# Low-order score matmuls in differential and MLA attention widened to the full 128-row contraction, with tile buffers rebalanced

A Trainium2 kernel in Tile, reviewed for correctness before it was run.

## The reference

~~~python
import math
import jax, jax.numpy as jnp
from jax import lax
import numpy as np
D_MODEL = 2048
BATCH = 1
SEQ = 256
DEPTH = 1
GRID_W = 64
CTX_LEN = 256
DA_HEADS = 8
DA_HEAD_DIM = 64
DA_V = 2 * DA_HEAD_DIM
MLA_HEADS = 8
MLA_Q_RANK = 512
MLA_KV_RANK = 256
MLA_NOPE = 128
MLA_ROPE = 64
MLA_V = 128
MLA_SCALE = (MLA_NOPE + MLA_ROPE) ** -0.5
ROPE_DIM = 64
ROPE_THETA = 10000.0
FFN_HIDDEN = -(-8 * D_MODEL // (3 * 256)) * 256
Q_BLOCK = 128
EPS = 1e-6
DA_Q_W = DA_HEADS * 2 * DA_HEAD_DIM
DA_K_W = DA_HEADS * 2 * DA_HEAD_DIM
DA_V_W = DA_HEADS * DA_V
_IN_SIZES = (DA_Q_W, DA_K_W, DA_V_W, MLA_Q_RANK, MLA_KV_RANK, MLA_ROPE, D_MODEL, D_MODEL)
_IN_SPLITS = tuple(sum(_IN_SIZES[:i + 1]) for i in range(len(_IN_SIZES) - 1))
IN_W = sum(_IN_SIZES)
kernel_name = "hybrid_diffattn_mla_gated_dit_block"
def _rmsnorm(x, g):
    xf = x.astype(jnp.float32)
    y = xf * lax.rsqrt(jnp.mean(xf * xf, axis=-1, keepdims=True) + EPS)
    return (y * g.astype(jnp.float32)).astype(x.dtype)
def _modulate(h, shift, scale):
    return h * (1 + scale) + shift
def _swiglu(h, w_gate, w_up, w_down):
    return (jax.nn.silu(h @ w_gate) * (h @ w_up)) @ w_down
def _rope_tables(n):
    t = jnp.arange(n, dtype=jnp.int32)
    row = (t // GRID_W).astype(jnp.float32)
    col = (t % GRID_W).astype(jnp.float32)
    nf = ROPE_DIM // 4
    inv = ROPE_THETA ** (-jnp.arange(nf, dtype=jnp.float32) / nf)
    ar = row[:, None] * inv
    ac = col[:, None] * inv
    return (jnp.cos(ar), jnp.sin(ar), jnp.cos(ac), jnp.sin(ac))
def _rope_half(x, cos, sin):
    x1, x2 = jnp.split(x.astype(jnp.float32), 2, axis=-1)
    c = cos[None, :, None, :]
    s = sin[None, :, None, :]
    return jnp.concatenate([x1 * c - x2 * s, x2 * c + x1 * s], axis=-1)
def _axial_rope(x, tabs):
    cr, sr, cc, sc = tabs
    xr, xc = jnp.split(x, 2, axis=-1)
    return jnp.concatenate([_rope_half(xr, cr, sr), _rope_half(xc, cc, sc)], axis=-1).astype(x.dtype)
def _sweep_queries(q, block_fn):
    b, n, h, d = q.shape
    nb = n // Q_BLOCK
    qb = q.reshape(b, nb, Q_BLOCK, h, d).transpose(1, 0, 2, 3, 4)
    out = lax.map(block_fn, qb)
    return out.transpose(1, 0, 2, 3, 4).reshape(b, n, out.shape[3], out.shape[4])
def _diff_attend(q, k, v, lam):
    s = jnp.einsum("bqhd,bkhd->bhqk", q, k, preferred_element_type=jnp.float32) * (DA_HEAD_DIM ** -0.5)
    p = jax.nn.softmax(s, axis=-1)
    b, hh, nq, nk = p.shape
    p = p.reshape(b, hh // 2, 2, nq, nk)
    a = p[:, :, 0] - lam * p[:, :, 1]
    return jnp.einsum("bhqk,bkhd->bqhd", a.astype(v.dtype), v)
def _softmax_attend(q, k, v, scale):
    s = jnp.einsum("bqhd,bkhd->bhqk", q, k, preferred_element_type=jnp.float32) * scale
    p = jax.nn.softmax(s, axis=-1)
    return jnp.einsum("bhqk,bkhd->bqhd", p.astype(v.dtype), v)
def _project(h, w_in, mla_q_g, mla_kv_g, w_uq, w_ukv, tabs):
    b, n, _ = h.shape
    z = h @ w_in
    dq, dk, dv, cq, ckv, kr, ga, gb = jnp.split(z, _IN_SPLITS, axis=-1)
    dq = dq.reshape(b, n, 2 * DA_HEADS, DA_HEAD_DIM)
    dk = dk.reshape(b, n, 2 * DA_HEADS, DA_HEAD_DIM)
    dv = dv.reshape(b, n, DA_HEADS, DA_V)
    q = (_rmsnorm(cq, mla_q_g) @ w_uq).reshape(b, n, MLA_HEADS, MLA_NOPE + MLA_ROPE)
    kv = (_rmsnorm(ckv, mla_kv_g) @ w_ukv).reshape(b, n, MLA_HEADS, MLA_NOPE + MLA_V)
    q_nope, q_rope = jnp.split(q, [MLA_NOPE], axis=-1)
    k_nope, mv = jnp.split(kv, [MLA_NOPE], axis=-1)
    k_rope = kr[:, :, None, :]
    if tabs is not None:
        dq = _axial_rope(dq, tabs)
        dk = _axial_rope(dk, tabs)
        q_rope = _axial_rope(q_rope, tabs)
        k_rope = _axial_rope(k_rope, tabs)
    mq = jnp.concatenate([q_nope, q_rope], axis=-1)
    mk = jnp.concatenate([k_nope, jnp.broadcast_to(k_rope, (b, n, MLA_HEADS, MLA_ROPE))], axis=-1)
    return dq, dk, dv, mq, mk, mv, ga, gb
def _merge(o_da, o_mla, ga, gb, da_g, lam_init, w_o_da, w_o_mla, w_out):
    b, n = o_da.shape[:2]
    o_da = _rmsnorm(o_da, da_g) * (1.0 - lam_init)
    y_a = o_da.reshape(b, n, DA_HEADS * DA_V) @ w_o_da
    y_b = o_mla.reshape(b, n, MLA_HEADS * MLA_V) @ w_o_mla
    return (jax.nn.sigmoid(ga) * y_a + jax.nn.sigmoid(gb) * y_b) @ w_out
def setup_inputs(seed: int = 0) -> dict:
    key = jax.random.key(seed)
    ks = jax.random.split(key, 22)
    f32 = jnp.float32
    def w(k, shape, fan_in):
        return jax.random.normal(k, shape, f32) * fan_in ** -0.5
    def gain(k, shape):
        return 1.0 + 0.02 * jax.random.normal(k, shape, f32)
    return {
        "x": jax.random.normal(ks[0], (BATCH, SEQ, D_MODEL), f32),
        "c": jax.random.normal(ks[1], (BATCH, D_MODEL), f32),
        "ctx": jax.random.normal(ks[2], (BATCH, CTX_LEN, D_MODEL), f32),
        "c_ctx": jax.random.normal(ks[3], (D_MODEL,), f32),
        "w_ada": w(ks[4], (DEPTH, D_MODEL, 6 * D_MODEL), D_MODEL),
        "b_ada": 0.01 * jax.random.normal(ks[5], (DEPTH, 6 * D_MODEL), f32),
        "norm1_g": gain(ks[6], (DEPTH, D_MODEL)),
        "norm2_g": gain(ks[7], (DEPTH, D_MODEL)),
        "w_in": w(ks[8], (DEPTH, D_MODEL, IN_W), D_MODEL),
        "da_lambda": 0.1 * jax.random.normal(ks[9], (DEPTH, 4, DA_HEAD_DIM), f32),
        "da_subln_g": gain(ks[10], (DEPTH, DA_V)),
        "mla_q_norm_g": gain(ks[11], (DEPTH, MLA_Q_RANK)),
        "mla_kv_norm_g": gain(ks[12], (DEPTH, MLA_KV_RANK)),
        "w_uq": w(ks[13], (DEPTH, MLA_Q_RANK, MLA_HEADS * (MLA_NOPE + MLA_ROPE)), MLA_Q_RANK),
        "w_ukv": w(ks[14], (DEPTH, MLA_KV_RANK, MLA_HEADS * (MLA_NOPE + MLA_V)), MLA_KV_RANK),
        "w_o_da": w(ks[15], (DEPTH, DA_HEADS * DA_V, D_MODEL), DA_HEADS * DA_V),
        "w_o_mla": w(ks[16], (DEPTH, MLA_HEADS * MLA_V, D_MODEL), MLA_HEADS * MLA_V),
        "w_out": w(ks[17], (DEPTH, D_MODEL, D_MODEL), D_MODEL),
        "w_ffn_gate": w(ks[18], (DEPTH, D_MODEL, FFN_HIDDEN), D_MODEL),
        "w_ffn_up": w(ks[19], (DEPTH, D_MODEL, FFN_HIDDEN), D_MODEL),
        "w_ffn_down": w(ks[20], (DEPTH, FFN_HIDDEN, D_MODEL), FFN_HIDDEN),
        "final_norm_g": gain(ks[21], (D_MODEL,)),
    }
def reference(x, c, ctx, c_ctx, w_ada, b_ada, norm1_g, norm2_g, w_in, da_lambda, da_subln_g,
              mla_q_norm_g, mla_kv_norm_g, w_uq, w_ukv, w_o_da, w_o_mla, w_out,
              w_ffn_gate, w_ffn_up, w_ffn_down, final_norm_g):
    n = x.shape[1]
    tabs = _rope_tables(n)
    for i in range(DEPTH):
        last = i == DEPTH - 1
        lam_init = 0.8 - 0.6 * math.exp(-0.3 * i)
        lp = da_lambda[i].astype(jnp.float32)
        lam = jnp.exp(jnp.sum(lp[0] * lp[1])) - jnp.exp(jnp.sum(lp[2] * lp[3])) + lam_init
        mod = (jax.nn.silu(c) @ w_ada[i] + b_ada[i])[:, None, :]
        mod_c = jax.nn.silu(c_ctx) @ w_ada[i] + b_ada[i]
        sh1, sc1, g1, sh2, sc2, g2 = jnp.split(mod, 6, axis=-1)
        csh1, csc1, cg1, csh2, csc2, cg2 = jnp.split(mod_c, 6, axis=-1)
        h_lat = _modulate(_rmsnorm(x, norm1_g[i]), sh1, sc1)
        h_ctx = _modulate(_rmsnorm(ctx, norm1_g[i]), csh1, csc1)
        dq, dk, dv, mq, mk, mv, ga, gb = _project(
            h_lat, w_in[i], mla_q_norm_g[i], mla_kv_norm_g[i], w_uq[i], w_ukv[i], tabs)
        cdq, cdk, cdv, cmq, cmk, cmv, cga, cgb = _project(
            h_ctx, w_in[i], mla_q_norm_g[i], mla_kv_norm_g[i], w_uq[i], w_ukv[i], None)
        dk_all = jnp.concatenate([cdk, dk], axis=1)
        dv_all = jnp.concatenate([cdv, dv], axis=1)
        mk_all = jnp.concatenate([cmk, mk], axis=1)
        mv_all = jnp.concatenate([cmv, mv], axis=1)
        o_da = _sweep_queries(dq, lambda qb: _diff_attend(qb, dk_all, dv_all, lam))
        o_mla = _sweep_queries(mq, lambda qb: _softmax_attend(qb, mk_all, mv_all, MLA_SCALE))
        x = x + g1 * _merge(o_da, o_mla, ga, gb, da_subln_g[i], lam_init, w_o_da[i], w_o_mla[i], w_out[i])
        x = x + g2 * _swiglu(_modulate(_rmsnorm(x, norm2_g[i]), sh2, sc2),
                             w_ffn_gate[i], w_ffn_up[i], w_ffn_down[i])
        if not last:
            co_da = _diff_attend(cdq, cdk, cdv, lam)
            co_mla = _softmax_attend(cmq, cmk, cmv, MLA_SCALE)
            ctx = ctx + cg1 * _merge(co_da, co_mla, cga, cgb, da_subln_g[i], lam_init,
                                     w_o_da[i], w_o_mla[i], w_out[i])
            ctx = ctx + cg2 * _swiglu(_modulate(_rmsnorm(ctx, norm2_g[i]), csh2, csc2),
                                      w_ffn_gate[i], w_ffn_up[i], w_ffn_down[i])
    return _rmsnorm(x, final_norm_g)
_drawn_inputs = setup_inputs
def setup_inputs(seed=0):
    import zlib
    import numpy as np
    out = dict(_drawn_inputs(seed))
    spreads = {}
    factors = {'b_ada': 3.789,
     'norm1_g': 8.0,
     'norm2_g': 3.873,
     'da_lambda': 8.0,
     'da_subln_g': 24.118,
     'mla_q_norm_g': 8.0,
     'mla_kv_norm_g': 8.0,
     'final_norm_g': 7.496}
    for name, (base, spread) in spreads.items():
        noise = np.random.default_rng([zlib.crc32(name.encode()), seed]).standard_normal(out[name].shape)
        drawn = base * np.exp(spread * noise) if base else spread * noise
        out[name] = __import__('jax').numpy.asarray(drawn.astype(out[name].dtype))
    for name, factor in factors.items():
        out[name] = (out[name] * factor).astype(out[name].dtype)
    return out
~~~

## The kernel before

This version passed the check below.

~~~python
import math
from contextlib import ExitStack
from itertools import chain
import numpy as np
import concourse.bass as bass
import concourse.tile as tile
from concourse import mybir
from concourse._compat import with_exitstack
F32 = mybir.dt.float32
F32R = mybir.dt.float32r
AF = mybir.ActivationFunctionType
ALU = mybir.AluOpType
AX = mybir.AxisListType
PSUM = bass.MemoryType.PSUM
P = 128
D = 2048
KT = D // P
NTOK = 256
NH = 8
FFN = 5632
FT = FFN // P
EPS = 1e-6
LAM_INIT = 0.8 - 0.6 * math.exp(-0.0)
MLA_SCALE = 192 ** -0.5
DA_SCALE = 64 ** -0.5
ORDER = "k0 k1 q0 q1 a0 a1 k2 q2 a2 a3 k3 q3 a4 a5 a6 a7"
NCONST = 256 + 256
def _consts():
    nf = 16
    inv = (np.float32(10000.0) ** (-np.arange(nf, dtype=np.float32) / np.float32(nf))).astype(np.float32)
    t = np.arange(NTOK)
    row = (t // 64).astype(np.float32)
    col = (t % 64).astype(np.float32)
    out = np.zeros((P, NCONST), np.float32)
    for p in range(P):
        d = p % 64
        ang = (row if d < 32 else col) * inv[d % 16]
        out[p, :256] = np.cos(ang)
        out[p, 256:512] = np.sin(ang) * (-1.0 if d % 32 < 16 else 1.0)
    return out
def _tokens_last(inputs):
    return np.ascontiguousarray(np.concatenate([inputs["x"][0].T, inputs["ctx"][0].T], axis=1))
def _columns(inputs):
    out = np.zeros((P, 352), np.float32)
    at = 0
    for v in (inputs["c"], inputs["c_ctx"], inputs["norm1_g"], inputs["norm2_g"], inputs["mla_kv_norm_g"],
              inputs["mla_q_norm_g"], inputs["da_subln_g"]):
        v = v.reshape(-1, P).T
        out[:, at : at + v.shape[1]] = v
        at += v.shape[1]
    out[:, 128:224] = inputs["b_ada"].reshape(-1, P).T
    out[:, 224:352] = np.eye(P, dtype=np.float32)
    return out
@with_exitstack
def kernel_body(
    ctx: ExitStack,
    tc: tile.TileContext,
    xt, vecs, w_ada, b_ada, w_in, da_lambda, w_uq, w_ukv, w_o_da, w_o_mla, w_out, w_gate, w_up, w_down,
    final_g, consts, out,
):
    nc = tc.nc
    w_ada, w_in, w_uq, w_ukv = w_ada[0], w_in[0], w_uq[0], w_ukv[0]
    w_o_da, w_o_mla, w_out = w_o_da[0], w_o_mla[0], w_out[0]
    w_gate, w_up, w_down = w_gate[0], w_up[0], w_down[0]
    out = out[0]
    def pool(name, bufs=1, space=None, side=None):
        st = ExitStack()
        kw = {}
        if space is not None:
            kw["space"] = space
        if side is not None:
            kw["side"] = side
        pl = st.enter_context(tc.tile_pool(name=name, bufs=bufs, reuse_waits="tile", **kw))
        return pl, st.close
    const, _c0 = pool("const")
    ctx.callback(_c0)
    stream, _c1 = pool("stream")
    ctx.callback(_c1)
    pacc, _c2 = pool("pacc", space=PSUM)
    ctx.callback(_c2)
    def acc(name):
        return pacc.tile([P, 512], F32, tag="acc", name=name, bufs=4)
    def ps_s(name):
        return pacc.tile([P, 512], F32, tag="s", name=name, bufs=2)
    def ps_x(name):
        return pacc.tile([P, 512], F32, tag="x", name=name, bufs=2)
    uid = [0]
    def nm(s):
        uid[0] += 1
        return f"{s}{uid[0]}"
    class Acc:
        def __init__(self, t):
            self.t = t
            self.lead = None
        def mm(self, region, lhsT, rhs, last=False):
            key = id(region)
            if self.lead is None:
                self.lead = key
                nc.tensor.matmul(region, lhsT, rhs, start=True, stop=last)
            else:
                nc.tensor.matmul(region, lhsT, rhs, start=False, stop=last, skip_group_check=key != self.lead)
    def load_w(src, a, n):
        raw = stream.tile([P, 1024], F32, tag="raw", name=nm("raw"), bufs=5)
        v = raw[:, : a * n].rearrange("p (a n) -> p a n", a=a)
        nc.sync.dma_start(out=v, in_=src)
        return v
    def split_w(v, a, n):
        wh = stream.tile([P, 1024], F32R, tag="wh", name=nm("wh"), bufs=3)
        wl = stream.tile([P, 1024], F32R, tag="wl", name=nm("wl"), bufs=3)
        h = wh[:, : a * n].rearrange("p (a n) -> p a n", a=a)
        l = wl[:, : a * n].rearrange("p (a n) -> p a n", a=a)
        nc.scalar.copy(h, v)
        nc.vector.tensor_sub(l, v, h.bitcast(F32))
        return h, l
    def wunit(w, k0, a, c0, n):
        src = w[k0 * P : (k0 + a) * P, c0 : c0 + n].rearrange("(a p) n -> p a n", p=P)
        return split_w(load_w(src, a, n), a, n)
    def group_t(w, c0, n, nkt, acts, name, ups=2, tick=None, stagger=1):
        mt = n // P
        nb = len(acts)
        per = 2 // nb
        banks = [Acc(acc(nm(name))) for _ in range(max(1, mt // per))]
        regs = {}
        for m in range(mt):
            for b in range(nb):
                o = ((m % per) * nb + b) * 256
                regs[m, b] = banks[m // per].t[:, o : o + 256]
        nu = nkt // ups
        def part(u, h, l, ms):
            for k in range(ups):
                for m in ms:
                    for b, (ah, al) in enumerate(acts):
                        banks[m // per].mm(regs[m, b], h[:, k, m * P : (m + 1) * P], ah(u * ups + k))
                        banks[m // per].mm(regs[m, b], h[:, k, m * P : (m + 1) * P], al(u * ups + k))
            for k in range(ups):
                for m in reversed(ms):
                    for b, (ah, al) in reversed(list(enumerate(acts))):
                        banks[m // per].mm(regs[m, b], l[:, k, m * P : (m + 1) * P], ah(u * ups + k),
                                           last=u == nu - 1 and k == ups - 1)
        held = []
        for u in range(nu):
            h, l = wunit(w, u * ups, ups, c0, n)
            if u < nu - stagger:
                part(u, h, l, list(range(mt)))
            else:
                held.append((u, h, l))
            if tick is not None:
                tick()
        for m in range(0, mt, per):
            for u, h, l in held:
                part(u, h, l, list(range(m, min(m + per, mt))))
        return [b.t for b in banks]
    def group_b(w, c0, n, nkt, toks, name, ups=2, tick=None, stagger=0):
        nt = len(toks)
        per = 512 // n
        banks = [Acc(acc(nm(name))) for _ in range(nt // per)]
        regs = [banks[t // per].t[:, (t % per) * n : (t % per) * n + n] for t in range(nt)]
        nu = nkt // ups
        def part(u, h, l, order):
            for k in range(ups):
                kt = u * ups + k
                for t in order:
                    ah, al = toks[t]
                    banks[t // per].mm(regs[t], ah(kt), h[:, k, :])
                    banks[t // per].mm(regs[t], al(kt), h[:, k, :])
            for k in range(ups):
                kt = u * ups + k
                for t in reversed(order):
                    banks[t // per].mm(regs[t], toks[t][0](kt), l[:, k, :],
                                       last=u == nu - 1 and k == ups - 1)
        held = []
        for u in range(nu):
            h, l = wunit(w, u * ups, ups, c0, n)
            if u < nu - stagger:
                part(u, h, l, list(range(nt)))
            else:
                held.append((u, h, l))
            if tick is not None:
                tick()
        for t in range(nt):
            for u, h, l in held:
                part(u, h, l, [t])
        return [b.t for b in banks]
    cols = const.tile([P, 352], F32, name="cols")
    nc.scalar.dma_start(out=cols, in_=vecs)
    cst = const.tile([P, NCONST], F32, name="cst")
    cosT, sinT = cst[:, :256], cst[:, 256:512]
    ident = cols[:, 224:352]
    ones = const.tile([P, P], F32, name="ones")
    nc.vector.memset(ones, 1.0)
    mhalf = const.tile([P, 1], F32, name="mhalf")
    nc.vector.memset(mhalf, -0.5)
    epsc = const.tile([P, 1], F32, name="epsc")
    nc.vector.memset(epsc, EPS)
    silu = nc.scalar.activation(cols[:, :32], cols[:, :32], AF.Silu)
    n1g, n2g = cols[:, 32:48], cols[:, 48:64]
    kvg, qg, subg = cols[:, 64:66], cols[:, 66:70], cols[:, 70:71]
    bcol = cols[:, 128:224]
    nc.vector.tensor_scalar_mul(subg, subg, 1.0 - LAM_INIT)
    b1 = const.tile([P, 16], F32, name="b1")
    nc.vector.tensor_scalar_add(b1, bcol[:, 16:32], 1.0)
    ls = const.tile([P, 4], F32, name="ls")
    setup = stream.tile([P, 1024], F32, tag="wl", name="setup", bufs=3)
    lamb, lj = setup[:, 0:256], setup[:, 512:576]
    nc.scalar.dma_start(
        out=lamb, in_=da_lambda.rearrange("a f d -> (a f d)").partition_broadcast(P))
    for i in range(2):
        nc.vector.tensor_tensor_reduce(
            lj, lamb[:, i * 128 : i * 128 + 64], lamb[:, i * 128 + 64 : i * 128 + 128],
            op0=ALU.mult, op1=ALU.add, scale=1.0, scalar=0.0, accum_out=ls[:, i : i + 1])
    with tc.issue_after(silu.ins):
        nc.scalar.preload_act_table_set("natural_log_exp_and_others")
    nc.scalar.activation(ls[:, 0:2], ls[:, 0:2], AF.Exp)
    nlam = ls[:, 2:3]
    nc.vector.tensor_sub(nlam, ls[:, 1:2], ls[:, 0:1])
    nc.vector.tensor_scalar_add(nlam, nlam, -LAM_INIT)
    right, close_right = pool("right", side="right")
    hl = [right.tile([P, KT, 256], F32R, name=f"hl{i}") for i in range(2)]
    hcp, close_hc = pool("hcp", side="right")
    hc = [hcp.tile([P, KT, 256], F32R, name=f"hc{i}") for i in range(2)]
    xp, close_x = pool("xp", side="right")
    xnT = xp.tile([P, KT, 512], F32, name="xnT")
    c32 = xp.tile([P, KT, 32], F32, name="c32")
    nc.gpsimd.memset(c32, 0.0)
    nc.vector.tensor_copy(c32[:, :, 0:2], cols[:, 0:32].rearrange("p (v k) -> p k v", v=2))
    srp, close_sr = pool("srp", side="right")
    def rstd_col(dst, ssq, n):
        nc.vector.tensor_scalar(dst, ssq, 1.0 / n, EPS, op0=ALU.mult, op1=ALU.add)
        nc.gpsimd.tensor_tensor(dst, dst, mhalf, op=ALU.pow)
    kvp, close_kv = pool("kvp")
    ckvn = [kvp.tile([P, 2, 512], F32R, name=f"ckvn{i}") for i in range(2)]
    krn = [kvp.tile([P, 512], F32R, name=f"krn{i}") for i in range(2)]
    def newton(y, q, ps, n):
        nc.scalar.activation(y, ps, AF.Ln, bias=epsc, scale=1.0 / n)
        nc.scalar.activation(y, y, AF.Exp, scale=-0.5)
        nc.scalar.activation(q, y, AF.Square)
        nc.vector.scalar_tensor_tensor(q, ps, n * EPS, q, op0=ALU.add, op1=ALU.mult)
        nc.vector.tensor_scalar(q, q, -0.5 / n, 1.5, op0=ALU.mult, op1=ALU.add)
        nc.vector.tensor_mul(y, y, q)
    xsum = xp.tile([P, 1024], F32, name="xsum")
    for u in range(8):
        rs = slice(u * 2 * P, (u + 1) * 2 * P)
        xu = xnT[:, 2 * u : 2 * u + 2, :]
        nc.sync.dma_start(out=xu, in_=xt[rs, :].rearrange("(a p) n -> p a n", p=P))
        xu = xu.rearrange("p a n -> p (a n)")
        if u == 0:
            nc.scalar.activation(xsum, xu, AF.Square)
        else:
            sq = stream.tile([P, 1024], F32, tag="wh", name=nm("sq"), bufs=3)
            nc.scalar.activation(sq, xu, AF.Square)
            nc.vector.tensor_add(xsum, xsum, sq)
    ps = acc(nm("ps"))
    for i in range(2):
        nc.tensor.matmul(ps, ones, xsum[:, i * 512 : (i + 1) * 512], start=i == 0, stop=i == 1)
    rb = xsum[:, :512]
    newton(rb, xsum[:, 512:], ps, D)
    pgb = ps_x("pgb")
    g0 = [Acc(acc(nm("g0_"))) for _ in range(4)] + [Acc(ps_s(nm("g0_"))) for _ in range(2)] + [Acc(ps_x("g0_x"))]
    g0r = [(b.t[:, :256], b.t[:, 256:]) for b in g0]
    modc = xp.tile([P, KT, 2, 2], F32, name="modc")
    modr = xp.tile([P, 2, 2, 2], F32, name="modr")
    queue, last_load = [], [None]
    def pop(n):
        for f in queue[:n]:
            f()
        del queue[:n]
    bg = [iter(())]
    def tick():
        next(bg[0], None)
    def every(n):
        calls = [0]
        def f():
            calls[0] += 1
            if calls[0] % n == 0:
                tick()
        return f
    def drain():
        for _ in bg[0]:
            pass
    def mod_gemv(fb):
        for kt in (2 * fb, 2 * fb + 1):
            nc.vector.tensor_mul(xnT[:, kt, :], xnT[:, kt, :], rb)
        vs = {}
        for u in range(8):
            if fb == 0 and u >= 5:
                raw = stream.tile([P, 1024], F32, tag="raw", name=nm("raw"), bufs=5)
            else:
                raw = srp.tile([P, 1024], F32, tag="sraw", name=nm("sraw"), bufs=9)
            v = raw.rearrange("p (a s n) -> p a s n", a=2, s=2)
            for s in range(2):
                last_load[0] = nc.sync.dma_start(
                    out=v[:, :, s, :],
                    in_=w_ada[u * 2 * P : (u * 2 + 2) * P, s * D + fb * 256 : s * D + fb * 256 + 256]
                    .rearrange("(a p) n -> p a n", p=P))
            for a in range(2):
                vs[u * 2 + a] = v[:, a, :, :]
            if u % 2:
                for kt in range(u * 2 - 2, u * 2 + 2):
                    j = kt % 4
                    nc.tensor.matmul(pgb[32 * j : 32 * j + 32, :], c32[:, kt, :], vs[kt],
                                     start=kt < 4, stop=kt >= 12, tile_position=(0, 32 * j))
                if u == 1:
                    pop(max(0, len(queue) - 84))
                elif u < 7:
                    pop(22)
                else:
                    pop(10)
        res = xp.tile([P, 512], F32, tag="res", name=nm("res"), bufs=1)
        nc.scalar.copy(res, pgb)
        for j in range(4):
            nc.tensor.transpose(pgb[:, j * P : (j + 1) * P], res[:, j * P : (j + 1) * P], ident)
        pop(10)
        nc.vector.tensor_reduce(
            modr, pgb.rearrange("p (s i g v) -> p s i v g", s=2, i=2, g=4)[:, :, :, 0:2, :], axis=AX.X, op=ALU.add)
        for i in range(2):
            kt = fb * 2 + i
            nc.vector.tensor_scalar(modc[:, kt, 0, :], modr[:, 0, i, :], bcol[:, kt : kt + 1], None, op0=ALU.add)
            nc.vector.tensor_scalar(modc[:, kt, 1, :], modr[:, 1, i, :], b1[:, kt : kt + 1],
                                    n1g[:, kt : kt + 1], op0=ALU.add, op1=ALU.mult)
            for v, hh in enumerate((hl, hc)):
                sh, sc = modc[:, kt, 0, v : v + 1], modc[:, kt, 1, v : v + 1]
                xv = xnT[:, kt, v * 256 : v * 256 + 256]
                nc.scalar.activation(hh[0][:, kt, :], xv, AF.Identity, bias=sh, scale=sc)
                nc.vector.tensor_scalar(xv, xv, sc, sh, op0=ALU.mult, op1=ALU.add)
                nc.vector.tensor_sub(hh[1][:, kt, :], xv, hh[0][:, kt, :].bitcast(F32))
        queue.extend(first_group(fb))
    def first_group(fb):
        k0 = fb * 2
        rs = slice(k0 * P, (k0 + 2) * P)
        v = load_w(w_in[rs, 3584:3904].rearrange("(a p) n -> p a n", p=P), 2, 320)
        wh = stream.tile([P, 1024], F32R, tag="wh", name=nm("wh"), bufs=3)
        wl = stream.tile([P, 1024], F32R, tag="wl", name=nm("wl"), bufs=3)
        h1 = wh[:, :768].rearrange("p (a n) -> p a n", a=2)
        l1 = wl[:, :768].rearrange("p (a n) -> p a n", a=2)
        nc.scalar.copy(h1[:, :, :320], v)
        nc.vector.tensor_sub(l1[:, :, :320], v, h1[:, :, :320].bitcast(F32))
        nc.scalar.copy(h1[:, :, 320:], h1[:, :, 256:320].bitcast(F32))
        nc.scalar.copy(l1[:, :, 320:], l1[:, :, 256:320].bitcast(F32))
        h2, l2 = split_w(load_w(w_in[rs, 1024:1536].rearrange("(a p) n -> p a n", p=P), 2, 512), 2, 512)
        def cut(i, n):
            return (h1, l1)[i][:, :, n * P : (n + 1) * P] if n < 3 else (h2, l2)[i][:, :, (n - 3) * P : (n - 2) * P]
        wide = {0: 3, 1: 4, 2: 0, 3: 1, 4: 5, 5: 2, 6: 6}
        todo = []
        def put(bank, reg, l, r, last=False):
            todo.append(lambda: g0[bank].mm(reg, l, r, last=last))
        def one(m, a):
            kt = k0 + a
            end = kt == KT - 1
            w = cut(0, wide[m])[:, a, :]
            for b, hh in enumerate((hl, hc)):
                put(m, g0r[m][b], w, hh[0][:, kt, :])
                put(m, g0r[m][b], w, hh[1][:, kt, :])
            for b, hh in reversed(list(enumerate((hl, hc)))):
                put(m, g0r[m][b], cut(1, wide[m])[:, a, :], hh[0][:, kt, :], end)
        if fb < 7:
            for ms in ((2, 3, 5), (0, 1, 4, 6)):
                for a in range(2):
                    for m in ms:
                        one(m, a)
        else:
            for m in (0, 1, 5, 2, 3, 4, 6):
                for a in range(2):
                    one(m, a)
        return todo
    with tc.manual_schedule(engines={mybir.EngineType.PE}):
        for fb in range(8):
            mod_gemv(fb)
        pop(len(queue))
    with tc.issue_after(last_load[0].ins):
        nc.sync.dma_start(out=cst, in_=consts)
    close_sr()
    close_x()
    gcol = const.tile([P, 3, KT], F32, name="gcol")
    def gemv(chunk, sink):
        for hf in range(2):
            a = const.tile([P, 1024], F32, tag="gacc", name=nm("gacc"), bufs=1)
            c0 = chunk * D + hf * 1024
            for kt in range(KT):
                raw = stream.tile([P, 1024], F32, tag="raw", name=nm("raw"), bufs=5)
                nc.sync.dma_start(out=raw, in_=w_ada[kt * P : (kt + 1) * P, c0 : c0 + 1024])
                if kt == 0:
                    nc.vector.tensor_scalar_mul(a, raw, cols[:, kt : kt + 1])
                else:
                    nc.vector.scalar_tensor_tensor(a, raw, cols[:, kt : kt + 1], a, op0=ALU.mult, op1=ALU.add)
                if kt < KT - 1:
                    yield
            yield from sink(hf, a)
    def to_cols(dst, chunk):
        def sink(hf, a):
            ps = ps_x(nm("gs"))
            for j in range(4):
                nc.tensor.matmul(ps[32 * j : 32 * j + 32, :256], ones[:, :32], a[:, j * 256 : (j + 1) * 256],
                                 start=True, stop=True, tile_position=(0, 32 * j))
            nc.scalar.copy(a[:, :256], ps[:, :256])
            yield
            for b in range(2):
                nc.tensor.transpose(ps[:, 256 + b * P : 256 + (b + 1) * P], a[:, b * P : (b + 1) * P], ident)
            cs = slice(chunk * KT + hf * 8, chunk * KT + hf * 8 + 8)
            nc.vector.tensor_add(dst[:, hf * 8 : hf * 8 + 8].rearrange("p (j b) -> p j b", j=4),
                                 ps[:, 256:].rearrange("p (b j r) -> p j b r", b=2, j=4)[:, :, :, 0],
                                 bcol[:, cs].rearrange("p (j b) -> p j b", j=4))
            yield
        return sink
    g1c, sh2c, sc2c = gcol[:, 0, :], gcol[:, 1, :], gcol[:, 2, :]
    tp, close_tp = pool("tp")
    def t512(name="t"):
        return tp.tile([P, 512], F32, tag="t", name=nm(name), bufs=5)
    def t256(name="r"):
        return tp.tile([P, 256], F32, tag="r", name=nm(name), bufs=3)
    def col2(name="c"):
        return tp.tile([P, 2], F32, tag="c", name=nm(name), bufs=8)
    shuf = [i ^ 16 for i in range(32)]
    def split(hi, lo, src, scale=None):
        if scale is None:
            nc.scalar.copy(hi, src)
            nc.vector.tensor_sub(lo, src, hi.bitcast(F32))
        else:
            nc.scalar.mul(hi, src, scale)
            nc.vector.scalar_tensor_tensor(lo, src, scale, hi.bitcast(F32), op0=ALU.mult, op1=ALU.subtract)
    def rope_sum(src):
        rot, u = t256(), t256()
        nc.vector.stream_shuffle(rot, src, mask=shuf)
        nc.vector.tensor_mul(u, src, cosT)
        nc.vector.tensor_mul(rot, rot, sinT)
        nc.vector.tensor_add(u, u, rot)
        return u
    def rope(src, hi, lo, scale=None):
        split(hi, lo, rope_sum(src), scale)
    def rstd_rows(ps, n, width):
        mk = t512 if width > 256 else t256
        y, q = mk()[:, :width], mk()[:, :width]
        newton(y, q, ps, n)
        return y
    def act_t(pair):
        return (lambda kt: pair[0][:, kt, :], lambda kt: pair[1][:, kt, :])
    def act_tok(pair, t):
        return (lambda kt: pair[0][:, kt, t * P : (t + 1) * P], lambda kt: pair[1][:, kt, t * P : (t + 1) * P])
    LAT, CTX = act_t(hl), act_t(hc)
    TOKS4 = [act_tok(hl, 0), act_tok(hl, 1), act_tok(hc, 0), act_tok(hc, 1)]
    oTp, close_oT = pool("oT")
    oTa = [oTp.tile([P, NH, 256], F32R, name=f"oTa{i}") for i in range(2)]
    g0s = [b.t for b in g0]
    def evac_latent():
        pq = ps_x(nm("pq"))
        for i in range(2):
            sq = t512()
            nc.scalar.activation(sq, g0s[2 + i], AF.Square)
            nc.tensor.matmul(pq, ones, sq, start=i == 0, stop=i == 1)
        y = rstd_rows(pq, 256, 512)
        for i in range(2):
            t = t512()
            nc.vector.scalar_tensor_tensor(t, g0s[2 + i], kvg[:, i : i + 1], y, op0=ALU.mult, op1=ALU.mult)
            split(ckvn[0][:, i, :], ckvn[1][:, i, :], t)
        rope(g0s[5][:, :256], krn[0][:, :256], krn[1][:, :256])
        split(krn[0][:, 256:], krn[1][:, 256:], g0s[5][:, 256:])
    kp, close_kp = pool("kp")
    HALVES = ((slice(0, 64), slice(64, 128)), (slice(64, 128), slice(0, 64)))
    def evac_dk(ps):
        ks = [kp.tile([P, 512], F32R, tag=f"dk{i}", name=nm("dk"), bufs=4) for i in range(2)]
        u = rope_sum(ps[:, :256])
        for i, (own, other) in enumerate(HALVES):
            split(ks[i][own, 256:], ks[i][other, 256:], ps[own, 256:])
        for i, (own, other) in enumerate(HALVES):
            split(ks[i][own, :256], ks[i][other, :256], u[own, :])
        return ks
    def evac_dq(ps):
        r = []
        for j in range(2):
            qd = [kp.tile([P, 256], F32R, tag=f"dq{i}", name=nm("dq"), bufs=2) for i in range(2)]
            ql = kp.tile([P, 256], F32R, tag="dql", name=nm("dql"), bufs=2)
            u = rope_sum(ps[:, j * 256 : j * 256 + 256])
            for i, (own, other) in enumerate(HALVES):
                split(qd[i][own, :], ql[own, :], u[own, :], DA_SCALE)
                nc.scalar.mul(qd[i][other, :], u[own, :], DA_SCALE)
            r.append((qd, ql))
        return r
    def evac_dv(banks):
        r = []
        for i in range(2):
            vh = kp.tile([P, 4, P], F32R, tag="dvh", name=nm("dvh"), bufs=3)
            vl = kp.tile([P, 4, P], F32R, tag="dvl", name=nm("dvl"), bufs=3)
            for b in range(2):
                src = banks[b].rearrange("p (t n) -> p t n", t=2)[:, :, i * P : (i + 1) * P]
                split(vh[:, 2 * b : 2 * b + 2, :], vl[:, 2 * b : 2 * b + 2, :], src)
            r.append((vh, vl))
        return r
    def smax(ps, e, s):
        m = col2()
        nc.vector.tensor_reduce(m[:, 0:1], ps, axis=AX.X, op=ALU.max, negate=True)
        nc.scalar.activation(e, ps, AF.Exp, bias=m[:, 0:1], scale=1.0, accum_out=s)
    def pt_out(a, ph, pl, qt):
        pt = ps_x(nm("pt"))
        for j in range(4):
            nc.tensor.transpose(pt[:, j * P : (j + 1) * P], a[:, j * P : (j + 1) * P], ident)
        v = pt.rearrange("p (j q) -> p j q", j=4)
        split(ph[:, :, qt * P : (qt + 1) * P], pl[:, :, qt * P : (qt + 1) * P], v)
    def ptile():
        return (tp.tile([P, 4, 256], F32R, tag="ph", name=nm("ph"), bufs=2),
                tp.tile([P, 4, 256], F32R, tag="pl", name=nm("pl"), bufs=2))
    def av(vh, vl, ph, pl):
        po = ps_x(nm("po"))
        o = po[:, :256]
        for j in range(4):
            nc.tensor.matmul(o, vh[:, j, :], ph[:, j, :], start=j == 0, stop=False)
            nc.tensor.matmul(o, vl[:, j, :], ph[:, j, :], start=False, stop=False)
            nc.tensor.matmul(o, vh[:, j, :], pl[:, j, :], start=False, stop=j == 3)
        return po
    def mm3(o, l, r, start, stop):
        nc.tensor.matmul(o, l[0], r[0], start=start, stop=False)
        nc.tensor.matmul(o, l[0], r[1], start=False, stop=False)
        nc.tensor.matmul(o, l[1], r[0], start=False, stop=stop)
    def da_attention(h, q, k, v):
        ph, pl = ptile()
        for qt in range(2):
            e, s = [], col2()
            for i in range(2):
                ps = ps_s(nm("ps"))
                pr = slice(64 * i, 64 * i + 64)
                qs = slice(qt * P, (qt + 1) * P)
                nc.tensor.matmul(ps, q[0][i][:, qs], k[i], start=True, stop=False)
                nc.tensor.matmul(ps, q[1][pr, qs], k[i][pr, :], start=False, stop=True)
                ei = t512()
                smax(ps, ei, s[:, i : i + 1])
                e.append(ei)
            r = col2()
            nc.vector.reciprocal(r, s)
            nc.vector.tensor_mul(r[:, 1:2], r[:, 1:2], nlam)
            nc.scalar.mul(e[0], e[0], r[:, 0:1])
            nc.vector.scalar_tensor_tensor(e[0], e[1], r[:, 1:2], e[0], op0=ALU.mult, op1=ALU.add)
            pt_out(e[0], ph, pl, qt)
        po = av(v[0], v[1], ph, pl)
        sq = t256()
        nc.scalar.activation(sq, po[:, :256], AF.Square)
        nc.tensor.matmul(po[:, 256:], ones, sq, start=True, stop=True)
        y = rstd_rows(po[:, 256:], P, 256)
        nc.vector.scalar_tensor_tensor(y, po[:, :256], subg, y, op0=ALU.mult, op1=ALU.mult)
        split(oTa[0][:, h, :], oTa[1][:, h, :], y)
    bg[0] = chain(gemv(2, to_cols(g1c, 2)), gemv(4, to_cols(sc2c, 4)), gemv(3, to_cols(sh2c, 3)))
    for p in range(4):
        if p == 0:
            dk = [evac_dk(g0s[i]) for i in (0, 1)]
            evac_latent()
            dk += [evac_dk(g0s[i]) for i in (4, 6)]
        elif p == 1:
            dk = dk[2:]
        else:
            dk = [evac_dk(b) for b in group_t(w_in, 1024 + p * 256, 256, KT, [LAT, CTX], "dk", ups=4, tick=tick)]
        dq = evac_dq(group_t(w_in, p * 256, 256, KT, [LAT], "dq", ups=4)[0])
        dv = evac_dv(group_b(w_in, 2048 + p * 256, 256, KT, TOKS4, "dv", ups=4, tick=tick))
        for i in range(2):
            da_attention(2 * p + i, dq[i], dk[i], dv[i])
    close_kp()
    close_hc()
    oTbp, close_oTb = pool("oTbp")
    oTb = [oTbp.tile([P, NH, 256], F32R, name=f"oTb{i}") for i in range(2)]
    qp, close_qp = pool("qp")
    cq = group_t(w_in, 3072, 512, KT, [LAT], "cq", tick=None)
    cqn = [qp.tile([P, 4, 256], F32R, name=f"cqn{i}") for i in range(2)]
    pq = ps_x(nm("pq"))
    for i in range(2):
        sq = t512()
        nc.scalar.activation(sq, cq[i], AF.Square)
        for j in range(2):
            nc.tensor.matmul(pq[:, :256], ones, sq[:, j * 256 : j * 256 + 256], start=i + j == 0, stop=i + j == 2)
    y = rstd_rows(pq[:, :256], 512, 256)
    for i in range(4):
        t = t256()
        nc.vector.scalar_tensor_tensor(t, cq[i // 2][:, (i % 2) * 256 : (i % 2) * 256 + 256], qg[:, i : i + 1], y,
                                       op0=ALU.mult, op1=ALU.mult)
        split(cqn[0][:, i, :], cqn[1][:, i, :], t)
    kvs, qs_ = {}, {}
    def mla_kv(p):
        h, l = wunit(w_ukv, 0, 2, p * 512, 512)
        kn = []
        for i in range(2):
            b = acc(nm("kn"))
            for kt in range(2):
                cs = slice(i * 256, i * 256 + P)
                mm3(b, (h[:, kt, cs], l[:, kt, cs]), (ckvn[0][:, kt, :], ckvn[1][:, kt, :]), kt == 0, kt == 1)
            t = [qp.tile([P, 512], F32R, tag=f"kn{j}", name=nm("kn"), bufs=4) for j in range(2)]
            split(t[0], t[1], b)
            kn.append(t)
        vb = [Acc(acc(nm("mv"))), Acc(acc(nm("mv")))]
        hv = h.rearrange("p a (h n) -> p a h n", h=2)[:, :, :, 128:256]
        lv = l.rearrange("p a (h n) -> p a h n", h=2)[:, :, :, 128:256]
        vregs = [vb[t // 2].t[:, (t % 2) * 256 : (t % 2) * 256 + 256] for t in range(4)]
        for kt in range(2):
            for t in range(4):
                ts_ = slice(t * P, (t + 1) * P)
                vb[t // 2].mm(vregs[t], ckvn[0][:, kt, ts_], hv[:, kt])
                vb[t // 2].mm(vregs[t], ckvn[1][:, kt, ts_], hv[:, kt])
            for t in reversed(range(4)):
                ts_ = slice(t * P, (t + 1) * P)
                vb[t // 2].mm(vregs[t], ckvn[0][:, kt, ts_], lv[:, kt], last=kt == 1)
        mv = []
        for i in range(2):
            t = [qp.tile([P, 4, P], F32R, tag=f"mv{j}", name=nm("mv"), bufs=4) for j in range(2)]
            for b in range(2):
                src = vb[b].t.rearrange("p (t n) -> p t n", t=2)[:, :, i * P : (i + 1) * P]
                split(t[0][:, 2 * b : 2 * b + 2, :], t[1][:, 2 * b : 2 * b + 2, :], src)
            mv.append(t)
        kvs[p] = kn, mv
    def mla_q(p):
        qb = [Acc(acc(nm("qn"))), Acc(acc(nm("qr")))]
        regs = [qb[0].t[:, :256], qb[0].t[:, 256:], qb[1].t[:, :256]]
        for u in range(2):
            v = load_w(w_uq[u * 256 : (u + 1) * 256, p * 384 : (p + 1) * 384].rearrange("(a p) n -> p a n", p=P), 2, 384)
            wh = stream.tile([P, 1024], F32R, tag="wh", name=nm("wh"), bufs=3)
            wl = stream.tile([P, 1024], F32R, tag="wl", name=nm("wl"), bufs=3)
            vv = v.rearrange("p a (h n) -> p a h n", h=2)
            hv = wh[:, :768].rearrange("p (a n) -> p a n", a=2)
            lv = wl[:, :768].rearrange("p (a n) -> p a n", a=2)
            for n0, n1, o0 in ((0, 128, 0), (128, 192, 256)):
                w_ = n1 - n0
                dst = hv[:, :, o0 : o0 + 2 * w_].rearrange("p a (h n) -> p a h n", h=2)
                dl = lv[:, :, o0 : o0 + 2 * w_].rearrange("p a (h n) -> p a h n", h=2)
                nc.scalar.copy(dst, vv[:, :, :, n0:n1])
                nc.vector.tensor_sub(dl, vv[:, :, :, n0:n1], dst.bitcast(F32))
            for a in range(2):
                kt = u * 2 + a
                for m in (0, 1, 2):
                    b = qb[m // 2]
                    cs = slice(m * P, (m + 1) * P)
                    b.mm(regs[m], hv[:, a, cs], cqn[0][:, kt, :])
                    b.mm(regs[m], hv[:, a, cs], cqn[1][:, kt, :])
                for m in (2, 1, 0):
                    b = qb[m // 2]
                    cs = slice(m * P, (m + 1) * P)
                    b.mm(regs[m], lv[:, a, cs], cqn[0][:, kt, :], last=kt == 3)
        qn = []
        for i in range(2):
            t = [qp.tile([P, 256], F32R, tag=f"qn{j}", name=nm("qn"), bufs=2) for j in range(2)]
            split(t[0], t[1], regs[i], MLA_SCALE)
            qn.append(t)
        qr = [qp.tile([P, 256], F32R, tag=f"qr{j}", name=nm("qr"), bufs=2) for j in range(2)]
        u = rope_sum(regs[2])
        for i in range(2):
            own, other = slice(64 * i, 64 * i + 64), slice(64 - 64 * i, 128 - 64 * i)
            split(qr[i][own, :], qr[i][other, :], u[own, :], MLA_SCALE)
        qs_[p] = qn, qr
    def mla_attention(h):
        qn, qr = qs_[h // 2]
        kn, mv = kvs[h // 2]
        qn, kn, mv = qn[h % 2], kn[h % 2], mv[h % 2]
        ph, pl = ptile()
        pr = slice(64 * (h % 2), 64 * (h % 2) + 64)
        for qt in range(2):
            qs = slice(qt * P, (qt + 1) * P)
            ps = ps_s(nm("ps"))
            mm3(ps, (qn[0][:, qs], qn[1][:, qs]), (kn[0], kn[1]), True, False)
            nc.tensor.matmul(ps, qr[h % 2][:, qs], krn[0], start=False, stop=False)
            nc.tensor.matmul(ps, qr[h % 2][pr, qs], krn[1][pr, :], start=False, stop=True)
            e, s = t512(), col2()
            smax(ps, e, s[:, 0:1])
            nc.vector.reciprocal(s[:, 1:2], s[:, 0:1])
            nc.scalar.mul(e, e, s[:, 1:2])
            pt_out(e, ph, pl, qt)
        po = av(mv[0], mv[1], ph, pl)
        split(oTb[0][:, h, :], oTb[1][:, h, :], po[:, :256])
    for step in ORDER.split():
        (mla_kv if step[0] == "k" else mla_q if step[0] == "q" else mla_attention)(int(step[1:]))
    close_qp()
    mtp, close_mt = pool("mtp", side="right")
    mT = [mtp.tile([P, KT, 256], F32R, name=f"mT{i}") for i in range(2)]
    yp, close_yp = pool("yp")
    for g in range(4):
        c0 = g * 512
        sg = []
        for name, base in (("ga", 3904), ("gb", 5952)):
            bk = group_t(w_in, base + c0, 512, KT, [LAT], name, tick=every(2))
            t = yp.tile([P, 2, 512], F32, tag=name, name=nm(name), bufs=1)
            for i in range(2):
                nc.scalar.activation(t[:, i, :], bk[i], AF.Sigmoid)
            sg.append(t)
        for i, (w, ot) in enumerate(((w_o_da, oTa), (w_o_mla, oTb))):
            bk = group_t(w, c0, 512, 8, [act_t(ot)], "yab", tick=tick)
            for j in range(2):
                nc.vector.tensor_mul(sg[i][:, j, :], sg[i][:, j, :], bk[j])
        for j in range(2):
            nc.vector.tensor_add(sg[0][:, j, :], sg[0][:, j, :], sg[1][:, j, :])
            d = slice(g * 4 + j * 2, g * 4 + j * 2 + 2)
            split(mT[0][:, d, :].rearrange("p a n -> p (a n)"), mT[1][:, d, :].rearrange("p a n -> p (a n)"),
                  sg[0][:, j, :])
    close_yp()
    close_oTb()
    close_oT()
    close_tp()
    close_kv()
    tc.keep_in_program_order(nc.scalar.preload_act_table_set("natural_log_exp_and_others"))
    xtp, close_xt = pool("xtp")
    x2k = xtp.tile([P, 2, D], F32, name="x2k")
    h2p, close_h2 = pool("h2p")
    h2 = [h2p.tile([P, KT, 256], F32R, name=f"h2{i}") for i in range(2)]
    op, close_op = pool("op")
    x2T = op.tile([P, KT, 256], F32, name="x2T")
    gs2 = const.tile([P, KT], F32, name="gs2")
    sqa = op.tile([P, 512], F32, name="sqa")
    nc.gpsimd.memset(sqa, 0.0)
    pq = ps_x(nm("pq"))
    for g in range(4):
        nc.sync.dma_start(out=x2T[:, g * 4 : (g + 1) * 4, :],
                          in_=xt[g * 512 : (g + 1) * 512, :256].rearrange("(a p) n -> p a n", p=P))
        bk = group_t(w_out, g * 512, 512, KT, [act_t(mT)], "wo", tick=every(2), stagger=1)
        for j in range(2):
            for a in range(2):
                kt = g * 4 + j * 2 + a
                nc.vector.scalar_tensor_tensor(x2T[:, kt, :], bk[j][:, a * 256 : a * 256 + 256], g1c[:, kt : kt + 1],
                                               x2T[:, kt, :], op0=ALU.mult, op1=ALU.add)
            sq = op.tile([P, 512], F32, tag="sq", name=nm("sq"), bufs=2)
            k0 = g * 4 + j * 2
            nc.scalar.activation(sq, x2T[:, k0 : k0 + 2, :].rearrange("p a n -> p (a n)"), AF.Square)
            if g < 3:
                nc.vector.tensor_add(sqa, sqa, sq)
            else:
                if j == 0:
                    nc.tensor.matmul(pq[:, :256], ones, sqa[:, :256], start=True, stop=False)
                    nc.tensor.matmul(pq[:, :256], ones, sqa[:, 256:], start=False, stop=False)
                nc.tensor.matmul(pq[:, :256], ones, sq[:, :256], start=False, stop=False)
                nc.tensor.matmul(pq[:, :256], ones, sq[:, 256:], start=False, stop=j == 1)
    drain()
    nc.vector.scalar_tensor_tensor(gs2, sc2c, 1.0, n2g, op0=ALU.add, op1=ALU.mult)
    tp, close_tp = pool("tp3")
    y = rstd_rows(pq[:, :256], D, 256)
    for kt in range(KT):
        t = op.tile([P, 256], F32, tag="ht", name=nm("ht"), bufs=3)
        nc.vector.scalar_tensor_tensor(t, x2T[:, kt, :], gs2[:, kt : kt + 1], y, op0=ALU.mult, op1=ALU.mult)
        nc.scalar.activation(h2[0][:, kt, :], t, AF.Identity, bias=sh2c[:, kt : kt + 1])
        nc.vector.scalar_tensor_tensor(h2[1][:, kt, :], t, sh2c[:, kt : kt + 1], h2[0][:, kt, :].bitcast(F32),
                                       op0=ALU.add, op1=ALU.subtract)
    for g in range(4):
        for t in range(2):
            pt = ps_s(nm("pt"))
            for j in range(4):
                nc.tensor.transpose(pt[:, j * P : (j + 1) * P], x2T[:, g * 4 + j, t * P : (t + 1) * P], ident)
            nc.scalar.copy(x2k[:, t, g * 512 : (g + 1) * 512], pt)
    close_tp()
    close_op()
    close_mt()
    close_right()
    hp, close_hp = pool("hp", side="right")
    hid = [hp.tile([P, FT, 256], F32R, name=f"hid{i}") for i in range(2)]
    g2b = hp.tile([P, D], F32, name="g2b")
    nc.scalar.dma_start(out=g2b, in_=b_ada[0, 5 * D :].partition_broadcast(P))
    gp, close_gp = pool("gp")
    ones_r = hp.tile([P, P], F32R, name="ones_r")
    nc.scalar.copy(ones_r, ones)
    def keep(hf, a):
        h, l = split_w(a.rearrange("p (a n) -> p a n", a=2), 2, 512)
        for i in range(2):
            ps = ps_x(nm("gs"))
            nc.tensor.matmul(ps, ones_r, h[:, i, :], start=True, stop=False)
            nc.tensor.matmul(ps, ones_r, l[:, i, :], start=False, stop=True)
            gs = g2b[:, hf * 1024 + i * 512 : hf * 1024 + (i + 1) * 512]
            nc.vector.tensor_add(gs, gs, ps)
        yield
    bg[0] = gemv(5, keep)
    for g in range(11):
        c0 = g * 512
        bk = group_t(w_gate, c0, 512, KT, [act_t(h2)], "gate", tick=tick if g >= 2 else None)
        s = gp.tile([P, 2, 512], F32, tag="s", name=nm("s"), bufs=1)
        for j in range(2):
            nc.scalar.activation(s[:, j, :], bk[j], AF.Silu)
        bk = group_t(w_up, c0, 512, KT, [act_t(h2)], "up")
        for j in range(2):
            nc.vector.tensor_mul(s[:, j, :], s[:, j, :], bk[j])
            d = slice(g * 4 + j * 2, g * 4 + j * 2 + 2)
            split(hid[0][:, d, :].rearrange("p a n -> p (a n)"), hid[1][:, d, :].rearrange("p a n -> p (a n)"),
                  s[:, j, :])
    drain()
    HT = [act_tok(hid, 0), act_tok(hid, 1)]
    close_gp()
    close_h2()
    ssq = [const.tile([P, 5], F32, name=f"ssq{i}") for i in range(2)]
    dp, close_dp = pool("dp")
    fgb = dp.tile([P, D], F32, name="fgb")
    nc.scalar.dma_start(out=fgb, in_=final_g.partition_broadcast(P))
    for b in range(4):
        banks = group_b(w_down, b * 512, 512, FT, HT, "down", stagger=3 if b == 3 else 0)
        for t in range(2):
            u = dp.tile([P, 512], F32, tag="u", name=nm("u"), bufs=2)
            sq = dp.tile([P, 512], F32, tag="sq", name=nm("sq"), bufs=2)
            w = 512 if b < 3 else 256
            for j in range(512 // w):
                js, cs = slice(j * w, (j + 1) * w), slice(b * 512 + j * w, b * 512 + (j + 1) * w)
                nc.vector.tensor_mul(u[:, js], banks[t][:, js], g2b[:, cs])
                done = nc.vector.tensor_add(x2k[:, t, cs], x2k[:, t, cs], u[:, js])
                nc.scalar.activation(sq[:, js], x2k[:, t, cs], AF.Square, accum_out=ssq[t][:, b + j : b + j + 1])
            if b < 3:
                cs = slice(b * 512, (b + 1) * 512)
                nc.gpsimd.tensor_mul(x2k[:, t, cs], x2k[:, t, cs], fgb[:, cs])
    for t in range(2):
        r = const.tile([P, 1], F32, tag="fr", name=nm("fr"), bufs=2)
        nc.vector.reduce_sum(r, ssq[t], axis=AX.X)
        rstd_col(r, r, D)
        for b in range(4):
            cs = slice(b * 512, (b + 1) * 512)
            o = x2k[:, t, cs]
            if b == 3:
                with tc.issue_after(done.ins):
                    nc.vector.scalar_tensor_tensor(o, o, r, fgb[:, cs], op0=ALU.mult, op1=ALU.mult)
            elif b == 0:
                (nc.vector.tensor_scalar_mul if t else nc.scalar.mul)(o, o, r)
            else:
                nc.scalar.mul(o, o, r)
            (nc.scalar if t and b in (0, 2) else nc.sync).dma_start(out=out[t * P : (t + 1) * P, cs], in_=o)
    close_dp()
    close_hp()
    close_xt()
_INS = ["w_ada", "b_ada", "w_in", "da_lambda", "w_uq", "w_ukv", "w_o_da", "w_o_mla", "w_out",
        "w_ffn_gate", "w_ffn_up", "w_ffn_down", "final_norm_g"]
_OUTS = [((1, 256, 2048), "float32")]
def kernel(**inputs):
    import numpy as _np
    import concourse.bacc as _bacc
    import concourse.tile as _tile
    from concourse import mybir as _mybir
    from concourse.bass_utils import run_bass_kernel_spmd as _run
    nc = _bacc.Bacc("TRN2", target_bir_lowering=False, num_devices=1)
    arrays, args = {}, []
    data = [("xt", _tokens_last(inputs)), ("vecs", _columns(inputs))]
    data += [(n, _np.ascontiguousarray(inputs[n])) for n in _INS] + [("consts", _consts())]
    for name, a in data:
        arrays[f"in_{name}_dram"] = a
        args.append(nc.dram_tensor(f"in_{name}_dram", a.shape, _mybir.dt.from_np(a.dtype), kind="ExternalInput").ap())
    for i, (shape, dtype) in enumerate(_OUTS):
        dt = _mybir.dt.from_np(_np.dtype(dtype))
        args.append(nc.dram_tensor(f"out_{i}_dram", shape, dt, kind="ExternalOutput").ap())
    with _tile.TileContext(nc) as tc:
        kernel_body(tc, *args)
    r = _run(nc, [arrays], core_ids=[0])
    return r.results[0]["out_0_dram"]
~~~

## The change

Scores are computed from float32r hi/lo splits, and the low-order correction used a 64-row matmul on half of the partitions. The change makes each correction a full 128-row matmul. For differential attention the low part of q is now kept per sub-head and written to both partition halves, so it multiplies k-hi and k-lo together. For MLA the packed `qr` tile is multiplied by all of `krn[1]`, whose two halves already hold the same rope key. One `t512` buffer is given up to pay for the extra q-low tiles.

~~~diff
--- before.py
+++ after.py
@@ -403,9 +403,9 @@
         return sink
     g1c, sh2c, sc2c = gcol[:, 0, :], gcol[:, 1, :], gcol[:, 2, :]
     tp, close_tp = pool("tp")
     def t512(name="t"):
-        return tp.tile([P, 512], F32, tag="t", name=nm(name), bufs=5)
+        return tp.tile([P, 512], F32, tag="t", name=nm(name), bufs=4)
     def t256(name="r"):
         return tp.tile([P, 256], F32, tag="r", name=nm(name), bufs=3)
     def col2(name="c"):
         return tp.tile([P, 2], F32, tag="c", name=nm(name), bufs=8)
@@ -466,13 +466,15 @@
     def evac_dq(ps):
         r = []
         for j in range(2):
             qd = [kp.tile([P, 256], F32R, tag=f"dq{i}", name=nm("dq"), bufs=2) for i in range(2)]
-            ql = kp.tile([P, 256], F32R, tag="dql", name=nm("dql"), bufs=2)
+            ql = [kp.tile([P, 256], F32R, tag=f"dql{i}", name=nm("dql"), bufs=2) for i in range(2)]
             u = rope_sum(ps[:, j * 256 : j * 256 + 256])
             for i, (own, other) in enumerate(HALVES):
-                split(qd[i][own, :], ql[own, :], u[own, :], DA_SCALE)
+                split(qd[i][own, :], ql[i][own, :], u[own, :], DA_SCALE)
                 nc.scalar.mul(qd[i][other, :], u[own, :], DA_SCALE)
+                nc.vector.scalar_tensor_tensor(ql[i][other, :], u[own, :], DA_SCALE, qd[i][own, :].bitcast(F32),
+                                               op0=ALU.mult, op1=ALU.subtract)
             r.append((qd, ql))
         return r
     def evac_dv(banks):
         r = []
@@ -514,12 +516,11 @@
         for qt in range(2):
             e, s = [], col2()
             for i in range(2):
                 ps = ps_s(nm("ps"))
-                pr = slice(64 * i, 64 * i + 64)
                 qs = slice(qt * P, (qt + 1) * P)
                 nc.tensor.matmul(ps, q[0][i][:, qs], k[i], start=True, stop=False)
-                nc.tensor.matmul(ps, q[1][pr, qs], k[i][pr, :], start=False, stop=True)
+                nc.tensor.matmul(ps, q[1][i][:, qs], k[i], start=False, stop=True)
                 ei = t512()
                 smax(ps, ei, s[:, i : i + 1])
                 e.append(ei)
             r = col2()
@@ -642,15 +643,14 @@
         qn, qr = qs_[h // 2]
         kn, mv = kvs[h // 2]
         qn, kn, mv = qn[h % 2], kn[h % 2], mv[h % 2]
         ph, pl = ptile()
-        pr = slice(64 * (h % 2), 64 * (h % 2) + 64)
         for qt in range(2):
             qs = slice(qt * P, (qt + 1) * P)
             ps = ps_s(nm("ps"))
             mm3(ps, (qn[0][:, qs], qn[1][:, qs]), (kn[0], kn[1]), True, False)
             nc.tensor.matmul(ps, qr[h % 2][:, qs], krn[0], start=False, stop=False)
-            nc.tensor.matmul(ps, qr[h % 2][pr, qs], krn[1][pr, :], start=False, stop=True)
+            nc.tensor.matmul(ps, qr[h % 2][:, qs], krn[1], start=False, stop=True)
             e, s = t512(), col2()
             smax(ps, e, s[:, 0:1])
             nc.vector.reciprocal(s[:, 1:2], s[:, 0:1])
             nc.scalar.mul(e, e, s[:, 1:2])
~~~

## The check

The check is the build for the chip, then a run in the instruction-level simulator with its race detector on. The run must end, and the outputs must be finite and agree with the reference within bounds. The ways it can end:

A. it passes
B. a data race: two accesses to the same memory (SBUF, PSUM or DRAM) that nothing orders, a PSUM bank conflict among them
C. a semaphore race: a wait that different increments can meet, or an increment or clear that is not ordered with a wait and can change what the wait sees
D. deadlock or hang: instructions wait on each other for ever, whether the build finds the cycle, the simulator stops, or the run times out
E. NaN or inf turns up in an output or on the way
F. wrong values: finite, but they differ from the reference by more than the check allows
G. a read of memory that was never written or still holds another tile's data, or an access out of bounds
H. the build refuses the kernel: no space, an operand or instruction that the hardware rules do not allow, or a check of the builder such as low-precision accumulation
I. the chip stops the program with an error

## The review, before the run

**SBUF space (greatest risk).** While `kp` is open the left side holds these pools, per partition:
- `const` about 8.5 KiB.
- `stream` 20+12+12 = 44 KiB.
- `kvp` 12 KiB.
- `tp` about 29 KiB before the change.
- `oT` 16 KiB.
- `kp` 16+4+2+6+6 = 34 KiB before the change.

The right side holds `hl` and `hc`, 64 KiB. The sum is about 207.5 KiB, close to the roughly 208 KiB usable that the Trainium skill's SBUF page gives.

The old `dql` tag took 2 × 1 KiB. `dql0` and `dql1` take 4 × 1 KiB, so `kp` grows by 2 KiB. `t512` going from `bufs=5` to `bufs=4` frees one 512 × 4 B tile, also 2 KiB. Both pools are on the left stack and open together, so the peak is unchanged. Later pools that open while `tp` is still open gain 2 KiB.

**Slots of tag `t`.** The most tiles live at once, in program order:
- `evac_latent`: the two `sq` tiles die at the `pq` matmuls. Then `y` and `q` are live, then `y` and one `t`.
- `da_attention`: `e[0]` and `e[1]`, so 2. Both query tiles in flight fill 4, and the next head waits for the `pt_out` transposes, which depend on no later `t` tile.
- The `cq` square and `mla_attention`: 1 each.
- The `tp3` pool uses only `t256`, since the width there is 256.

Four slots never block an instruction on a later one, so less overlap is the only cost.

**Slots of `dql0`/`dql1`.** Each `evac_dq` call writes one tile per tag per `j`, two in all, against `bufs=2`. The next `p` waits for the previous pair's score matmuls, which come earlier in program order. This is the same pattern as `dq0`/`dq1`.

**Initialisation of `ql[i]`.** `split(qd[i][own, :], ql[i][own, :], ...)` fills one half, and the new `scalar_tensor_tensor` fills `ql[i][other, :]`. `HALVES` covers 0–63 and 64–127 for both `i`, so the 128-row read sees no unwritten bytes.

**Ordering.** The new op reads `qd[i][own]`, written by ScalarE, and `u[own]`, written by VectorE. Both are pool tiles, so the framework places the waits. ScalarE's write of `qd[i][other]` touches disjoint partitions.

**Operand rules.** Both SBUF inputs of the new op start at the same partition, so the two-input quadrant condition on the skill's VectorE page is met. An output in the other half is not new: `split(qr[i][own, :], qr[i][other, :], u[own, :], MLA_SCALE)` already issues this form. The output is F32R and the `bitcast(F32)` view matches `split`. The new matmuls have the shapes of the first matmul: 128×128 stationary, 128×512 moving, one bank.

**DA algebra.** `ks[i]` holds k-hi on `own` and k-lo on `other`, with the feature order kept. `qd[i]` holds q-hi on both halves, so the first matmul gives hi·hi + hi·lo. `ql[i]` holds q-lo on both, so the second gives lo·hi + lo·lo. The sum is the full product. The old code lacked only lo·lo.

**MLA algebra.** `qr[i]` holds hi on `own` and lo on `other`. `first_group` copies columns 256:320 to 320:384, so both halves of `krn[0]` are kr-hi and both of `krn[1]` kr-lo. `qr·krn[0]` is hi·hi + lo·hi, and `qr·krn[1]` is hi·lo + lo·lo. Nothing is counted twice. All of `krn[1]` is written in `evac_latent`: `rope` fills columns 0–255 and `split` the rest, on all 128 partitions.

**PSUM.** Start and stop flags are unchanged, with one group per `ps_s` bank. The second matmul accumulates over the same 128×512 region that the first one started.

**Leftover names.** `pr` had a single use in each attention function, and both are gone. `q[1][i][:, qs]` matches the new list, and `evac_dq` has no other consumer.

**Least trust.** The SBUF peak is nearly full, but the exchange is exact to the byte.

A 94%, B 0.5%, C 0.5%, D 1.5%, E 0.5%, F 1%, G 0.5%, H 1%, I 0.5%.
Forecast: A.

## The result

The version passed the check. It also gave the right result on a Trainium2 chip.

## An earlier try

An earlier version of this change was refused by the build:

~~~text
ValueError: Not enough space for pool "kp" with 36 kb per partition, max_allocated=0 in MemoryType.SB. There was 34.1875 kb per partition left
  Pool allocated at kernel.py:73
  line 829, in kernel: kernel_body(tc, *args)
~~~

From that version to this one:

~~~diff
--- before.py
+++ after.py
@@ -404,7 +404,7 @@
     g1c, sh2c, sc2c = gcol[:, 0, :], gcol[:, 1, :], gcol[:, 2, :]
     tp, close_tp = pool("tp")
     def t512(name="t"):
-        return tp.tile([P, 512], F32, tag="t", name=nm(name), bufs=5)
+        return tp.tile([P, 512], F32, tag="t", name=nm(name), bufs=4)
     def t256(name="r"):
         return tp.tile([P, 256], F32, tag="r", name=nm(name), bufs=3)
     def col2(name="c"):
~~~

## Which parts matter

Each of these was run through the same check:

- the change without its part at lines 407 to 407 (from `return tp.tile([P, 512], F32, tag="t", name=nm(name), bufs=5)`) of the kernel before: was refused by the build ("ValueError: Not enough space for pool "kp" with 36 kb per partition, max_allocated=0 in MemoryType.SB. There was 34.1875 kb per partition left /   Pool allocated at kernel.py:73 /   line 829, in kernel: kernel_body(tc, *args)")

## Why

**SBUF space.** This is the place the runs decide. The build message gives both numbers: `kp` needs 36 KiB per partition and 34.1875 KiB were left, so the earlier try was short by 1.8125 KiB.

The code accounts for the 36:
- `dk0` and `dk1` take 16.
- `dq0` and `dq1` take 4.
- `dql0` and `dql1` take 4.
- `dvh` and `dvl` take 12.

Before the change `dql` took 2, so `kp` needed 34 and fitted. `tag="t"` holds tiles of 512 × 4 B, or 2 KiB. Going to `bufs=4` therefore leaves 36.1875 KiB, and 192 bytes per partition stay free.

The earlier try and the run without line 407 stop with the same message, so this line is what lets the rest of the change be built. Giving up one `tag="r"` tile instead would free only 1 KiB and still be about 0.8 KiB short (not run).

**Four slots under tag `t`.** In `da_attention` each query tile takes two, `ei` for `i` in 0 and 1, so both query tiles take four. The first tile of the next head needs a slot of an earlier `e`. The last readers of those are the `scalar_tensor_tensor` that adds `e[1]` into `e[0]` and the transposes in `pt_out`, all earlier in code order, and none of them waits for a later `t` tile. In `evac_latent` the squares end at the `pq` matmuls before `y` and `q` are needed. The passing run shows no deadlock; what the lost slot costs in time is not run.

**Every row of `ql[i]` is written.** The matmul `q[1][i][:, qs]` now reads 128 rows. `split(qd[i][own, :], ql[i][own, :], u[own, :], DA_SCALE)` fills one half and the new op on `ql[i][other, :]` fills the other. `HALVES` makes them 0–63 and 64–127 for both `i`. Without the new op, half of the stationary operand would be read without this tile having written it; the simulator fills memory that was never written with NaN and refuses most reads of bytes that still belong to an earlier tile (not run).

**The operands of the new op.** Both SBUF inputs, `u[own, :]` and `qd[i][own, :].bitcast(F32)`, start on the same partition. `qd[i][other, :]` comes from the same scaling of the same `u[own, :]`, but using it would start the inputs in different quadrants. The Trainium skill's page "VectorE: DVE Perf Modes" says the compiler back end refuses that for this instruction (not run).

**The sums.** In differential attention `ks[i]` has k-hi on `own` and k-lo on `other`.
- `qd[i]` has q-hi on both halves, so the first matmul gives hi·hi + hi·lo.
- `ql[i]` has q-lo on both, so the second gives lo·hi + lo·lo.

In MLA `qr` has hi on `own` and lo on `other`, while both halves of `krn[0]` are k-hi and both of `krn[1]` are k-lo. They match because `first_group` repeats columns 256:320 at 320:384. The two matmuls give hi·hi + lo·hi and hi·lo + lo·lo. No product is counted twice, and only lo·lo is new.

Widening the second matmul with `qd[i]` as its stationary operand would have doubled hi·hi and hi·lo and lost lo·hi (not run).

**PSUM.** The start and stop flags and the 128×512 region of each `ps_s` bank are as before.

**Not settled.** Only line 407 was left out in a run. The init, operand and algebra arguments rest on the code, the one passing run of the check and the right result on a chip. No run compares speed or error before and after.

## On a chip

The version gave the right result on a Trainium2 chip, so correctness there is not open for that run. Nothing shown gives its time on a chip, or whether the full-height matmuls gain more than the lost `t` slot costs.

## The review in hindsight

The forecast was right. The step that decided it was to set the growth of `kp` against the shrinking of `t512` as two exact figures: "`kp` grows by 2 KiB" and "frees one 512 × 4 B tile, also 2 KiB", in pools that are open together. That argument needs no exact limit, because the version before had passed. The build message confirms it: 36 KiB is the size the review's list for `kp` gives after the change, and without line 407 the pool does not fit.

Its absolute sum was looser. "About 207.5 KiB" against "roughly 208 KiB" suggests half a KiB of room, where the message leaves 0.1875 KiB. The conclusion did not lean on that sum.

The other closures, on the two halves of `ql[i]`, the same start partition of the inputs and the four products, each point to a line. They agree with the pass, though no run tests them one by one.

## What to carry to other kernels

When a change adds tiles to a pool in a nearly full SBUF, multiply out each tag as bufs times tile bytes and compare growth with what is freed in pools open at the same moment. Here 2 KiB decided between a refusal and a pass with 192 bytes to spare. When a buffer count is cut to pay for it, count the tiles live together and check that the last readers of the old ones come earlier in the code. When a matmul is widened to more rows, find the writer of each added row in both operands and list the products so that none is counted twice.
